# A change to a kernel

A Trainium2 kernel in raw Bass. Each change is traced through the code before it is run; then its result is given, and at the end why.

## The inputs

From the reference program:

~~~python
D_MODEL = 1024
BATCH = 1
SEQ = 1024
DEPTH = 2
D_MIX = D_MODEL
A_WIDTH = D_MIX // 2
A_GROUPS = 8
A_GDIM = A_WIDTH // A_GROUPS
CHUNK = 128
B_HEADS = 8
HEAD_DIM = (D_MIX - A_WIDTH) // B_HEADS
B_WIDTH = B_HEADS * HEAD_DIM
IDX_HEADS = 8
IDX_DIM = HEAD_DIM
TOPK_MAX = 256
Q_BLOCK = 128
ROPE_THETA = 10000.0
LN_EPS = 1e-5
ALPHA = (2.0 * DEPTH) ** 0.25
BETA = (8.0 * DEPTH) ** -0.25
SPLITS = (A_WIDTH, A_WIDTH, A_WIDTH, B_WIDTH, HEAD_DIM, HEAD_DIM, B_WIDTH,
          IDX_HEADS * IDX_DIM, IDX_DIM, IDX_HEADS)
D_IN = sum(SPLITS)
SPLIT_POINTS = tuple(int(p) for p in np.cumsum(SPLITS)[:-1])
DEPTH_2 = 1
GRID_W = 64
PLE_DIM = 256
ATT_HEADS = 8
ATT_KV_HEADS = 2
HEAD_DIM_2 = 128
DN_HEADS = 8
DN_DK = 128
DN_DV = 128
CONV_K = 5
CHUNK_2 = 64
EPS = 1e-6
ATT_W = ATT_HEADS * HEAD_DIM_2
KV_W = ATT_KV_HEADS * HEAD_DIM_2
DN_KW = DN_HEADS * DN_DK
DN_VW = DN_HEADS * DN_DV
_drawn_inputs = setup_inputs
def setup_inputs(seed=0):
    out = dict(first_inputs(seed))
    for name, value in second_inputs(seed + 1).items():
        if name != "x":
            out[name + "_2"] = value
    return out
def setup_inputs(seed=0):
    import zlib
    import numpy as np
    out = dict(_drawn_inputs(seed))
    spreads = {}
    factors = {'v_norm_g': 8.0,
     'v_norm_b': 8.0,
     'b_spatial': 8.0,
     'norm_pre_2': 2.885,
     'q_norm_2': 8.0,
     'k_norm_2': 8.0,
     'dn_norm_2': 21.26,
     'norm_post_2': 13.985,
     'ple_norm_2': 18.176}
    for name, (base, spread) in spreads.items():
        noise = np.random.default_rng([zlib.crc32(name.encode()), seed]).standard_normal(out[name].shape)
        drawn = base * np.exp(spread * noise) if base else spread * noise
        out[name] = __import__('jax').numpy.asarray(drawn.astype(out[name].dtype))
    for name, factor in factors.items():
        out[name] = (out[name] * factor).astype(out[name].dtype)
    return out
~~~

## The kernel

This version passes the check below. Parts that the changes do not touch are left out, as marked.

~~~python
from contextlib import ExitStack
import numpy as np
import concourse.bass as bass
from concourse import mybir
F32 = mybir.dt.float32
F32R = mybir.dt.float32r
I32 = mybir.dt.int32
U32 = mybir.dt.uint32
ALU = mybir.AluOpType
ACT = mybir.ActivationFunctionType
AX = mybir.AxisListType.X
P = 128
SEQ = 1024
D = 1024
NT = SEQ // P
KC = D // P
HALF = 512
DEPTH = 2
A_W = 512
GROUPS = 8
GD = A_W // GROUPS
HEADS = 8
# ... lines 23 to 76 left out
class Core:
    def __init__(self, nc, t, keep):
        self.nc, self.t, self.keep, self.n = nc, t, keep, 0
        self.sems = []
        self.out_stored = [nc.alloc_semaphore(f"out_stored{i}") for i in range(3)]
        self.ps = keep.enter_context(nc.psum_tensor("psum", [P, 8, HALF], F32))
    def sem(self, name):
        self.n += 1
        self.sems.append(self.nc.alloc_semaphore(f"{name}_{self.n}"))
        return self.sems[-1]
# ... lines 87 to 91 left out
    def sb(self, ctx, name, shape, dt=F32, side="left"):
        self.n += 1
        return ctx.enter_context(self.nc.sbuf_tensor(name, shape, dt, side=side))
# ... lines 95 to 163 left out
class FirstTile:
    def __init__(self, k, ctx, l):
# ... lines 166 to 173 left out
        self.power = k.sb(ctx, f"power_first_{l}", [P, 1], side="right")
        (self.s_x, self.s_w, self.s_st, self.s_mv, self.s_pow, self.s_rstd, self.s_xn, self.s_xT, self.s_hf) = (
# ... lines 176 to 184 left out
    def stats(self, dve):
        dve.wait_ge(self.s_x, 16)
        for i in range(2):
            dve.bn_stats(self.st[:, i, :], self.x[:, i * HALF:(i + 1) * HALF]).then_inc(self.s_st, 1)
        dve.wait_ge(self.s_st, 2)
        dve.bn_aggr(self.mv[:, :], self.st[:, :, :]).then_inc(self.s_mv, 1)
    def rstd(self, pool):
        pool.memset(self.power[:, :], -0.5).then_inc(self.s_pow, 1)
        pool.wait_ge(self.s_mv, 1)
        pool.tensor_scalar(self.rs[:, :], self.mv[:, 1:2], LN_EPS, None, ALU.add).then_inc(self.s_pow, 1)
        pool.wait_ge(self.s_pow, 2)
        pool.tensor_tensor(self.rs[:, :], self.rs[:, :], self.power[:, :], ALU.pow).then_inc(self.s_rstd, 1)
# ... lines 197 to 211 left out
class InputsAhead:
    def __init__(self, k, ctx):
# ... lines 214 to 220 left out
        self.power = k.sb(ctx, "fpow_ahead", [P, 1], side="right")
        (self.s_np, self.s_sx, self.s_pow, self.s_rx, self.s_xn, self.s_xT, self.s_hf, self.s_hi, self.s_lo, self.s_st,
# ... lines 223 to 252 left out
    def rstd(self, pool, n):
        if n == 0:
            pool.memset(self.power[:, :], -0.5).then_inc(self.s_pow, 1)
        pool.wait_ge(self.s_sx, n + 1)
        pool.tensor_scalar(self.rs[:, n:n + 1], self.ss[:, n:n + 1], 1.0 / D, EPS, ALU.mult, ALU.add).then_inc(self.s_pow, 1)
        pool.wait_ge(self.s_pow, n + 2)
        pool.tensor_tensor(self.rs[:, n:n + 1], self.rs[:, n:n + 1], self.power[:, :], ALU.pow).then_inc(self.s_rx, 1)
# ... lines 260 to 275 left out
    def split(self, dve):
        dve.wait_ge(self.s_hi, 1)
        dve.tensor_tensor(self.hs0[:, 1], self.hf[:, :].rearrange("p (c q) -> p c q", q=P), self.hs0[:, 0].bitcast(F32),
                          ALU.subtract).then_inc(self.s_lo, 1)
    def store_h(self, sp):
        sp.wait_ge(self.s_hf, 1)
        sp.dma_start(self.k.t["hTd"][:, :, 0:P], self.hf[:, :].rearrange("p (c q) -> p c q", q=P)).then_inc(self.s_st, 16)
def stage_conditioning(k, first):
    nc, t, ps = k.nc, k.t, k.ps
    with ExitStack() as ctx:
# ... lines 286 to 298 left out
        block = ctx.enter_context(nc.Block())
# ... lines 300 to 365 left out
def stage_index_inputs(k, l, x_in, h, first):
    nc, t, ps = k.nc, k.t, k.ps
    XB = 2
    with ExitStack() as ctx:
# ... lines 370 to 377 left out
        power = k.sb(ctx, f"power_{l}", [P, 1])
# ... lines 379 to 388 left out
        s_mm, s_rope, s_rT, s_out, s_ch, s_pow = (k.sem(n) for n in
                                                  ("projected", "roped", "ropedT", "kept", "dve_chain", "pow_chain"))
        s_hf, s_hi, s_lo = k.sem("hT_float"), k.sem("hT_hi"), k.sem("hT_lo")
# ... lines 392 to 398 left out
        block = ctx.enter_context(nc.Block())
# ... lines 400 to 417 left out
        def _(pool):
            pool.memset(power[:, :], -0.5).then_inc(s_pow, 1)
            pool.wait_ge(s_pow, 1)
            cd.clear(pool)
            def split_hT(n):
                pool.wait_ge(s_hi, n + 1)
                tk = slice(n * P, (n + 1) * P)
                pool.tensor_tensor(h.hT[:, 1, :, tk], hf[n % 2], h.hT[:, 0, :, tk].bitcast(F32),
                                   ALU.subtract).then_inc(s_lo, 1)
            for n in range(1, NT):
                pool.wait_ge(s_mv, n)
                pool.tensor_scalar(rstd[:, n:n + 1], mv[:, n, 1:2], LN_EPS, None, ALU.add).then_inc(s_pow, 1)
                pool.wait_ge(s_pow, n + 1)
                pool.tensor_tensor(rstd[:, n:n + 1], rstd[:, n:n + 1], power[:, :], ALU.pow).then_inc(s_rstd, 1)
# ... lines 432 to 434 left out
        def _(pe):
# ... lines 436 to 445 left out
            def project(n):
# ... lines 447 to 462 left out
                mm.then_inc(s_mm, 1)
# ... lines 464 to 481 left out
        def _(act):
            def modulate(n):
                act.wait_ge(s_xT, n)
                if n >= 2:
                    act.wait_ge(s_mm, n - 1)
                    act.wait_ge(s_lo, n - 1)
# ... lines 488 to 513 left out
        def _(dve):
# ... lines 515 to 524 left out
            def rope(n):
                dve.wait_ge(s_mm, n + 1)
# ... lines 527 to 564 left out
                if n:
                    gather(n - 1, 1)
                    rope(n - 1)
                    gather(n - 1, 2)
# ... lines 569 to 575 stand in the diff
    SCORED = NB * HEADS
    CHUNKS = (Q0, V0, ZA0, U0, ZB0)
    OWN = NB - 2
    WIDE = SC_OFF[NB] - SC_OFF[OWN]
# ... lines 580 to 584 left out
    with ExitStack() as ctx:
        ring = h.qs[:, :, :].rearrange("p r (x n) -> p r x n", x=2)
        RING, STAGING, LEAD, TMP = HEADS, 3, 2, 4
        PRE_RING, PRE, PRE_TILES, LAG = 4, KC, NT // 2, 5
        SLICES = len(CHUNKS) * KC
        pre = k.sb(ctx, f"prering_{l}", [P, PRE_RING, 2, HALF], F32R)
        stg = [k.sb(ctx, f"stg{i}_{l}", [P, HALF]) for i in range(STAGING)]
        tmp = [k.sb(ctx, f"ptmp{i}_{l}", [P, HALF]) for i in range(TMP)]
# ... lines 593 to 608 left out
        s_w = [k.sem(f"w_loaded{i}") for i in range(STAGING)]
        s_st = [k.sem(f"stored{i}") for i in range(TMP)]
        s_hi, s_lo, s_used, s_mm, s_ev, s_pre = (k.sem(n) for n in (
            "w_hi", "w_lo", "slice_used", "projected", "evacuated", "early_slice_used"))
# ... lines 613 to 619 stand in the diff
            c, kc = divmod(j, KC)
            if kc < KC - 1:
                eng.wait_ge(s_used, c * (KC - 1) + kc + 1)
            else:
                eng.wait_ge(s_mm, NT * (c + 1))
        def bank(m):
            return ps[:, (m + PRE_TILES) % NT, :]
        @block.sync
        def _(sp):
            w = t["w_in"][l].rearrange("(k p) n -> p k n", p=P)
            for n in range(PRE + SLICES):
                c, kc = place(n)
                if n >= STAGING:
                    sp.wait_ge(s_lo, n - STAGING + 1)
                sp.dma_start(stg[n % STAGING][:, :], w[:, kc, CHUNKS[c]:CHUNKS[c] + HALF]).then_inc(s_w[n % STAGING], 16)
        @block.tensor
        def _(pe):
            def early(q):
                kc, r = divmod(q, 3 * PRE_TILES)
                m, x = divmod(r, 3)
                if r == 0:
                    pe.wait_ge(s_lo, kc + 1)
# ... lines 642 to 645 left out
                if kc == KC - 1:
                    if x == 2:
                        mm.then_inc(s_mm, 1)
                elif r == 3 * PRE_TILES - 1:
                    mm.then_inc(s_pre, 1)
            n = 0
            for i in BLOCKS:
                keys = (i + 1) * P
                for hd in range(HEADS):
# ... lines 655 to 662 left out
                    if n >= LAG:
                        early(2 * (n - LAG))
                        early(2 * (n - LAG) + 1)
                    n += 1
            for q in range(2 * (SCORED - LAG), PRE * 3 * PRE_TILES):
                early(q)
            pe.wait_ge(s_relu, SCORED)
            for j in range(SLICES):
                c, kc = divmod(j, KC)
                pe.wait_ge(s_lo, PRE + j + 1)
                w_hi, w_lo = ring[:, j % RING, 0, :], ring[:, j % RING, 1, :]
                for m in range(0 if c else PRE_TILES, NT):
                    if kc == 0 and c:
                        pe.wait_ge(s_ev, (c - 1) * NT + m + 1)
                    if CHUNKS[c] == ZB0:
# ... lines 678 to 686 left out
                    if kc == KC - 1:
                        mm.then_inc(s_mm, 1)
# ... lines 689 to 691 left out
        def _(act):
            def w_hi(n):
                act.wait_ge(s_w[n % STAGING], 16 * (n // STAGING + 1))
                if n < PRE:
# ... lines 696 to 698 left out
                else:
                    j = n - PRE
# ... lines 701 to 706 left out
            def store(u):
                c, m = divmod(u, NT)
                act.wait_ge(s_ev, u + 1)
                if CHUNKS[c] == ZB0:
# ... lines 711 to 714 left out
                act.dma_start(dst, tmp[u % TMP][:, :]).then_inc(s_st[u % TMP], 16)
            def evacuate(units):
                for u in units:
                    c, m = divmod(u, NT)
                    act.wait_ge(s_mm, u + 1)
                    if u >= TMP:
                        act.wait_ge(s_st[u % TMP], 16 * (u // TMP))
                    act.activation(tmp[u % TMP][:, :], bank(m),
                                   ACT.Silu if CHUNKS[c] in (ZA0, ZB0) else ACT.Copy).then_inc(s_ev, 1)
# ... lines 724 to 731 left out
            for i in BLOCKS:
                keys = (i + 1) * P
                for hd in range(HEADS):
# ... lines 735 to 740 left out
                    if n % (SCORED // PRE) == 1:
                        w_hi(n // (SCORED // PRE))
                    n += 1
            for j in range(SLICES):
                w_hi(PRE + j)
                if j == PRE_TILES - 1:
                    evacuate(range(PRE_TILES))
                if j >= LEAD and (j - LEAD) % KC == KC - 1:
                    c = (j - LEAD) // KC
                    evacuate(range(c * NT if c else PRE_TILES, (c + 1) * NT))
                for r in range(ROUNDS_AT.get(j, 0)):
# ... lines 752 to 759 stand in the diff
            def w_lo(n):
                pool.wait_ge(s_hi, n + 1)
                if n < PRE:
                    dst = pre[:, n % PRE_RING]
                else:
                    dst = ring[:, (n - PRE) % RING]
                pool.tensor_tensor(dst[:, 1, :], stg[n % STAGING][:, :], dst[:, 0, :].bitcast(F32),
                                   ALU.subtract).then_inc(s_lo, 1)
# ... lines 768 to 795 left out
            for n in range(PRE):
                w_lo(n)
            r = 0
            for j in range(SLICES):
                w_lo(PRE + j)
# ... lines 801 to 814 left out
        def _(dve):
# ... lines 816 to 884 left out
            dve.wait_ge(s_rest, 1)
            finish(own)
            dve.wait_ge(s_found, 1)
            dve.tensor_scalar(cand[:, OWN:NB].bitcast(I32), whigh[:, :], -1.0, 32768.0, ALU.mult, ALU.add)
# ... lines 889 to 895 stand in the diff
    TILE = (1, 2, 3, 4, 5, 6, 7, 0)
    VT = NT // 2
    scale = float(HD ** -0.5)
    VALUE_SLOTS = 3
    ROWS = GH // 2 * P
    with ExitStack() as ctx:
# ... lines 902 to 908 left out
        nm = k.sb(ctx, f"nm_{l}", [P, N])
        rs = k.sb(ctx, f"rs_{l}", [P, N])
        ri = k.sb(ctx, f"ri_{l}", [P, N])
        gq = [k.sb(ctx, f"gq{i}_{l}", [P, HALF]) for i in range(2)]
# ... lines 913 to 922 stand in the diff
        st = k.sb(ctx, f"gst_{l}", [P, VT, 6])
        mv = k.sb(ctx, f"gmv_{l}", [P, 2, VT, 2])
        rstd = k.sb(ctx, f"grstd_{l}", [P, 2, VT])
        power = k.sb(ctx, f"gpow_{l}", [P, VT])
# ... lines 927 to 929 left out
        s_in, s_hi, s_lo, s_mv, s_rstd, s_vc, s_vg, s_vn, s_uz, s_wm, s_mix, s_pow = (k.sem(n) for n in (
            "inputs", "q_hi", "q_lo", "mean_var", "rstd", "v_centred", "v_scaled", "v_normed", "u_times_z", "w_masked",
            "mixed", "power"))
        s_q = [k.sem(f"q_loaded{i}") for i in range(2)]
        s_zb = [k.sem(f"zb_loaded{i}") for i in range(2)]
        s_za = [k.sem(f"za_loaded{i}") for i in range(2)]
# ... lines 936 to 942 stand in the diff
            return n // HEADS + 2 if n % HEADS == 6 and n // HEADS + 2 < NT else None
        def y_after(n):
            i, hd = divmod(n, HEADS)
# ... lines 946 to 961 left out
        def _(sp):
            def load_q(m):
                if m >= 2:
                    sp.wait_ge(s_lo, m - 1)
                sp.dma_start(gq[m % 2][:, :], t["pj"][0, :, TILE[m], :]).then_inc(s_q[m % 2], 16)
            def load_zb(i):
                if i >= 2:
                    sp.wait_ge(s_y, 2 * (i - 1))
                cols = slice(TILE[i] * P, (TILE[i] + 1) * P)
                sp.dma_start(zb[i % 2][:, :, :], t["pj_zbT"][:, :, cols]).then_inc(s_zb[i % 2], 16)
            def load_za(m):
                if m >= 2:
                    sp.wait_ge(s_uz, m - 1)
                sp.dma_start(za[m % 2][:, :], t["pj"][2, :, m, :]).then_inc(s_za[m % 2], 16)
            def load_v(b):
                if b:
                    sp.wait_ge(s_mix, 4 * b)
                sp.dma_start(gv[:, :, :], t["pj"][1, :, VT * b:VT * (b + 1), :]).then_inc(s_v, 16)
            def load_u(b):
                if b:
                    sp.wait_ge(s_T, y_turn(VT * b - 1) + 1)
                sp.dma_start(uz[:, :, :], t["pj"][3, :, VT * b:VT * (b + 1), :]).then_inc(s_u, 16)
            def store_b(i):
                sp.wait_ge(s_y, 2 * (i + 1))
                cols = slice(TILE[i] * P, (TILE[i] + 1) * P)
                sp.dma_start(t["yTd"][:, 4:8, cols], yb[i % 2][:, :, :]).then_inc(s_bst[i % 2], 16)
# ... lines 988 to 1002 stand in the diff
            load_za(1)
# ... lines 1004 to 1010 stand in the diff
                    if i + 1 < NT:
                        load_zb(i + 1)
                if i in (2, 5):
# ... lines 1014 to 1029 left out
        def _(pe):
# ... lines 1031 to 1054 left out
            def turn_q(m):
                pe.wait_ge(s_lo, m + 1)
# ... lines 1057 to 1083 left out
            def values(v, slot):
# ... lines 1085 to 1087 left out
                    pe.wait_ge(s_pT, turn_at[GH * v + 3] + len(parts(v // 2)))
                for kb in range(slot * (i + 1) // VALUE_SLOTS, (slot + 1) * (i + 1) // VALUE_SLOTS):
                    for b in range(2):
                        mm = pe.matmul(ps[HD * b:HD * (b + 1), 6, 0:ROWS], h.val[:, kb, b, :], pT[v % 2][:, kb, b, :, :],
# ... lines 1092 to 1102 stand in the diff
                if n + AHEAD < N:
                    scores(n + AHEAD)
                if values_after(n) is not None:
                    values(*values_after(n))
# ... lines 1107 to 1116 left out
        def _(act):
# ... lines 1118 to 1151 left out
            for n in range(N):
                if n + AHEAD - 1 < N:
                    exps(n + AHEAD - 1)
                keep_probs(n)
                if q_after(n) is not None:
                    keep_q(q_after(n))
                if y_after(n) is not None:
# ... lines 1159 to 1165 stand in the diff
                                   sq[m % 2][:, :, 0, :], ALU.subtract).then_inc(s_lo, 1)
            def variance(b):
                pool.wait_ge(s_mv, b + 1)
                pool.tensor_scalar(rstd[:, b, :], mv[:, b, :, 1], LN_EPS, None, ALU.add).then_inc(s_pow, 1)
                pool.wait_ge(s_pow, b + 2)
                pool.tensor_tensor(rstd[:, b, :], rstd[:, b, :], power[:, :], ALU.pow).then_inc(s_rstd, 1)
            def scale_v(m):
                pool.wait_ge(s_vc, m + 1)
                pool.tensor_tensor(gv[:, m % VT, :], gv[:, m % VT, :], vg[:, 0, :], ALU.mult).then_inc(s_vg, 1)
                pool.wait_ge(s_vg, m + 1)
# ... lines 1176 to 1181 stand in the diff
            for i in range(NT):
                if i + 2 < NT:
                    low(i + 2)
# ... lines 1185 to 1190 left out
        def _(dve):
# ... lines 1192 to 1245 left out
            def v_stats(b, j):
                dve.wait_ge(s_v, 16 * (b + 1))
# ... lines 1248 to 1256 left out
            def times_z(b, j):
                m = VT * b + j
                dve.wait_ge(s_u, 16 * (b + 1))
                dve.wait_ge(s_za[m % 2], 16 * (m // 2 + 1))
                dve.tensor_tensor(uz[:, j, :], uz[:, j, :], za[m % 2][:, :], ALU.mult).then_inc(s_uz, 1)
            rope_products(0)
# ... lines 1263 to 1268 stand in the diff
            for n in range(AHEAD):
                mask(n)
            dve.wait_ge(s_in, 64)
            for n in range(N):
                i, hd = divmod(n, HEADS)
                if n + AHEAD < N:
                    mask(n + AHEAD)
                if n % GH == GH - 1:
                    invert(n // GH)
                if n >= 2 * GH and n % GH == 0:
# ... lines 1279 to 1293 left out
def stage_first_output(k, l, x_in, x_out, first, ahead):
    nc, t, ps = k.nc, k.t, k.ps
    with ExitStack() as ctx:
# ... lines 1297 to 1299 left out
        LEAD, SLOTS = 3, 4
# ... lines 1301 to 1314 left out
        power = k.sb(ctx, f"opow_{l}", [P, 1])
        s_gb, s_mm, s_g, s_mv, s_rstd, s_pow, s_o, s_ch = (k.sem(n) for n in (
            "gb_loaded", "projected", "gated", "mean_var", "rstd", "pool_chain", "done",
            "dve_chain"))
        s_x = [k.sem(f"x_loaded{i}") for i in range(2)]
        s_st = [k.sem(f"x_stored{i}") for i in range(3)]
        block = ctx.enter_context(nc.Block())
        @block.sync
        def _(sp):
# ... lines 1324 to 1341 left out
            for n in range(NT + 1):
# ... lines 1343 to 1350 left out
                if n:
                    sp.wait_ge(s_o, n)
                    sp.dma_start(x_out[(n - 1) * P:n * P, :], zb[(n - 1) % 3][:, :]).then_inc(s_st[(n - 1) % 3], 16)
                if first and n == 3:
                    sp.wait_ge(s_st[0], 16)
                    first.load_x(sp, x_out)
                    first.load_w(sp)
                if ahead and n == 3:
                    sp.wait_ge(s_st[0], 16)
# ... lines 1360 to 1364 left out
                if ahead and n == 4:
                    sp.wait_ge(s_st[1], 16)
# ... lines 1367 to 1370 left out
            for i in range(3):
                sp.wait_ge(s_st[i], 16 * len(range(i, NT, 3)))
            if ahead:
                sp.wait_ge(ahead.s_st, 16)
        @block.tensor
        def _(pe):
            def part(n, kc):
# ... lines 1378 to 1382 left out
                if kc == KC - 1:
                    mm.then_inc(s_mm, 1)
# ... lines 1385 to 1403 left out
        def _(act):
            def y_hi(n):
                act.wait_ge(s_yl[n % YF], 16 * (n // YF + 1))
                if n >= YS:
                    act.wait_ge(s_mm, n - YS + 1)
# ... lines 1409 to 1428 left out
        def _(pool):
            pool.memset(power[:, :], -0.5).then_inc(s_pow, 1)
# ... lines 1431 to 1436 left out
            for n in range(NT):
# ... lines 1438 to 1440 left out
                pool.tensor_scalar(rstd[:, n:n + 1], mv[:, n, 1:2], LN_EPS, None, ALU.add).then_inc(s_pow, 1)
                pool.wait_ge(s_pow, n + 2)
                pool.tensor_tensor(rstd[:, n:n + 1], rstd[:, n:n + 1], power[:, :], ALU.pow).then_inc(s_rstd, 1)
# ... lines 1444 to 1451 left out
        def _(dve):
# ... lines 1453 to 1457 left out
            for n in range(NT + 1):
# ... lines 1459 to 1464 left out
                if n < NT:
                    z = zb[n % 3]
                    if n >= 3:
                        dve.wait_ge(s_st[n % 3], 16 * (n // 3))
                    dve.wait_ge(s_mm, n + 1)
# ... lines 1470 to 1488 left out
def stage_attention_inputs(k, a, ahead):
    nc, t, ps = k.nc, k.t, k.ps
    NH = HALF // D2
    CH = 3
# ... lines 1493 to 1496 left out
    SLICES, STAGING = CH * KC, 4
    with ExitStack() as ctx:
# ... lines 1499 to 1516 left out
        power = k.sb(ctx, "fpow", [P, NH])
        (s_in, s_sx, s_rx, s_xn, s_xT, s_hf, s_hi, s_lo, s_whi, s_wlo, s_mm, s_sq, s_v, s_sum, s_rh, s_cd, s_rp, s_rT,
         s_kept, s_ch, s_pow) = (k.sem(n) for n in (
# ... lines 1520 to 1524 left out
        s_st = [k.sem(f"h_stored{i}") for i in range(2)]
        block = ctx.enter_context(nc.Block())
# ... lines 1527 to 1533 left out
        def _(sp):
# ... lines 1535 to 1546 left out
            def store_h(n):
                sp.wait_ge(s_hf, n)
                sp.dma_start(t["hTd"][:, :, n * P:(n + 1) * P], hf[n % 2][:, :, :]).then_inc(s_st[n % 2], 16)
# ... lines 1550 to 1554 left out
            sp.dma_start(wn[:, 0, :], t["q_norm_2"].to_broadcast([P, D2])).then_inc(s_in, 16)
            sp.dma_start(wn[:, 1, :], t["k_norm_2"].to_broadcast([P, D2])).then_inc(s_in, 16)
            sp.dma_start(rope[:, :, :, :], t["c_rope"]).then_inc(s_in, 16)
            store_h(1)
            for v in range(KC + STAGING, SLICES):
# ... lines 1560 to 1566 left out
            for i in range(2):
                sp.wait_ge(s_st[i], 16 * len(range(1, NT)[(i + 1) % 2::2]))
        @block.gpsimd
        def _(pool):
            pool.memset(power[:, :], -0.5).then_inc(s_pow, 1)
            pool.wait_ge(s_pow, 1)
            done = [1]
            def rsqrt(dst, src, size, pw, sem):
                pool.tensor_scalar(dst, src, 1.0 / size, EPS, ALU.mult, ALU.add).then_inc(s_pow, 1)
                done[0] += 1
                pool.wait_ge(s_pow, done[0])
                pool.tensor_tensor(dst, dst, pw, ALU.pow).then_inc(sem, 1)
            def rstd_x(n):
                pool.wait_ge(s_sx, n - 1)
                rsqrt(rx[:, n:n + 1], ssx[:, n:n + 1], D, power[:, 0:1], s_rx)
            def rstd_heads(u):
                pool.wait_ge(s_sum, u + 1)
                rsqrt(rh[:, u, :], ssh[:, u, :], D2, power[:, :], s_rh)
# ... lines 1585 to 1590 left out
            for v in range(KC, SLICES):
# ... lines 1592 to 1606 left out
        def _(pe):
# ... lines 1608 to 1618 left out
            for u, (n, c) in enumerate(UNITS):
                if n:
                    pe.wait_ge(s_lo, n)
# ... lines 1622 to 1629 left out
                mm.then_inc(s_mm, 1)
# ... lines 1631 to 1639 left out
        def _(act):
# ... lines 1641 to 1646 left out
            def scale_h(n):
                act.wait_ge(s_xT, n)
                if n >= 3:
                    act.wait_ge(s_lo, n - 2)
                    act.wait_ge(s_st[n % 2], 16 * ((n - 1) // 2))
# ... lines 1652 to 1660 left out
            def squares(u):
                n, c = UNITS[u]
                act.wait_ge(s_mm, u + 1)
# ... lines 1664 to 1666 left out
                if c == 0:
                    act.activation(a.v[:, n, :], ps[:, 2 + u % 3, KVH * D2:], ACT.Copy).then_inc(s_v, 1)
            def keep_turned(n):
                act.wait_ge(s_rT, n + 1)
                if n == NT - 2:
                    act.wait_ge(s_wlo, SLICES - KC)
# ... lines 1673 to 1704 left out
        def _(dve):
# ... lines 1706 to 1709 left out
            def split_h(n):
                dve.wait_ge(s_hf, n)
                if n >= 2:
                    dve.wait_ge(s_mm, last(n - 2) + 1)
                dve.tensor_copy(hs[n % 2][:, 0], hf[n % 2][:, :, :]).then_inc(s_hi, 1)
                dve.wait_ge(s_hi, n)
                dve.tensor_tensor(hs[n % 2][:, 1], hf[n % 2][:, :, :], hs[n % 2][:, 0].bitcast(F32),
                                  ALU.subtract).then_inc(s_lo, 1)
# ... lines 1718 to 1727 left out
            dve.wait_ge(s_in, 48)
            for u, (n, c) in enumerate(UNITS):
# ... lines 1730 to 1743 left out
                if c == 0:
                    dve.wait_ge(s_v, kv_units(u))
# ... lines 1746 to 1764 left out
def stage_dense_attention(k, a, branch):
# ... lines 1766 to 1770 left out
    with ExitStack() as ctx:
# ... lines 1772 to 1781 left out
        s_qk, s_nm, s_exp, s_ri, s_row, s_rk, s_T, s_pT, s_lo, s_pv, s_o, s_ch = (k.sem(n) for n in (
# ... lines 1783 to 1788 left out
        block = ctx.enter_context(nc.Block())
# ... lines 1790 to 1798 left out
        def _(pe):
# ... lines 1800 to 1813 left out
            def turn(n):
                pe.wait_ge(s_exp, n + 1)
                for c in range(2):
                    u = 2 * n + c
                    if u >= 2:
                        pe.wait_ge(s_lo, u - 1)
# ... lines 1820 to 1832 left out
            def values(m, piece):
                if piece == 0:
                    pe.wait_ge(s_lo, 2 * G * (m + 1))
# ... lines 1836 to 1923 left out
        def _(dve):
# ... lines 1925 to 1933 left out
            def keep_low(n):
                for c in range(2):
                    dve.wait_ge(s_pT, 2 * n + c + 1)
                    dst = pT[n // G % 2][:, :, 4 * c:4 * c + 4, n % G, :]
                    dve.tensor_tensor(dst[:, 1], ps[:, 4 + c, :].rearrange("p (b q) -> p b q", b=4),
                                      dst[:, 0].bitcast(F32), ALU.subtract).then_inc(s_lo, 1)
# ... lines 1940 to 1971 left out
class MixAhead:
    TILES = 3
# ... lines 1974 to 1977 left out
def stage_branch(k, yT, w_branch, gate_off, silu_off, mix_out, y_in=None, mix_in=None, ahead=None, conv=None, first=None):
# ... lines 1979 to 1982 left out
    RING, STAGING, LEAD, TMP, U = 4, 3, 2, 3, 8
    SLICES = len(kinds) * KC
    DONE = 1 if first else 0
    with ExitStack() as ctx:
# ... lines 1987 to 1995 left out
        s_hi, s_lo, s_hhi, s_hlo, s_yhi, s_ylo = (k.sem(n) for n in ("w_hi", "w_lo", "hT_hi", "hT_lo", "y_hi", "y_lo"))
        s_used, s_mm, s_act, s_sm, s_in, s_mul, s_add, s_st = (k.sem(n) for n in (
            "slice_used", "projected", "activated", "silu_used", "mix_loaded", "multiplied", "mixed", "stored"))
        s_chi, s_clo = k.sem("conv_hi_ahead"), k.sem("conv_lo_ahead")
        block = ctx.enter_context(nc.Block())
        def loads(n, ring):
            return 16 * (n // ring + 1 - (1 if first and n % ring == 0 else 0))
        def wait_slice(eng, n):
# ... lines 2004 to 2006 left out
            else:
                eng.wait_ge(s_mm, U * (c + 1))
        @block.sync
        def _(sp):
            win = t["w_in_2"][0].rearrange("(k p) n -> p k n", p=P)
            wbr = w_branch[0].rearrange("(k p) n -> p k n", p=P)
            for n in range(DONE, SLICES):
# ... lines 2014 to 2019 left out
                if n >= STAGING + DONE:
                    sp.wait_ge(s_lo, n - STAGING + 1 - DONE)
# ... lines 2022 to 2034 left out
                if mix_in is not None and c == GATED and kc == KC - 1:
                    sp.wait_ge(s_ylo, KC)
                    sp.dma_start(yT[:, :, :], mix_in).then_inc(s_in, 16)
            if ahead:
                for half in range(2):
                    n = SLICES + half
                    sp.wait_ge(s_lo, n - STAGING + 1)
# ... lines 2042 to 2044 left out
            for f in range(KC):
                sp.wait_ge(s_add, 2 * f + 2)
                sp.dma_start(mix_out[:, f, kept:], mixT[:, f, kept:]).then_inc(s_st, 16)
            sp.wait_ge(s_st, 16 * KC)
        @block.tensor
        def _(pe):
            for n in range(SLICES):
# ... lines 2052 to 2056 left out
                if n >= DONE:
                    pe.wait_ge(s_lo, n + 1 - DONE)
                w = ring[:, n % RING] if n >= DONE else first.w[:, :, :]
                w_hi, w_lo = w[:, 0, :], w[:, 1, :]
                for m in range(U):
# ... lines 2062 to 2071 left out
                    if kc == KC - 1:
                        mm.then_inc(s_mm, 1)
# ... lines 2074 to 2076 left out
        def _(act):
            def activate(c):
                what, part = kinds[c]
                for m in range(U):
                    u = c * U + m
                    f, half = divmod(m, 2)
                    act.wait_ge(s_mm, u + 1)
                    if what == "silu":
                        if u >= TMP:
                            act.wait_ge(s_sm, u - TMP + 1)
                        act.activation(tmp[u % TMP][:, :], ps[:, m, :], ACT.Silu).then_inc(s_act, 1)
# ... lines 2088 to 2110 left out
        def _(pool):
            for n in range(DONE, SLICES):
# ... lines 2113 to 2122 left out
                pool.tensor_tensor(ring[:, n % RING, 1, :], stg[n % STAGING][:, :], ring[:, n % RING, 0, :].bitcast(F32),
                                   ALU.subtract).then_inc(s_lo, 1)
            if ahead:
                for half in range(2):
# ... lines 2127 to 2129 left out
                    pool.tensor_tensor(ahead.w0[:, 1, at], stg[n % STAGING][:, :], ahead.w0[:, 0, at].bitcast(F32),
                                       ALU.subtract).then_inc(s_lo, 1)
        @block.vector
        def _(dve):
# ... lines 2134 to 2138 left out
            for u in range(2 * U):
# ... lines 2140 to 2144 left out
                dve.tensor_tensor(dst, dst, tmp[u % TMP][:, :], ALU.mult).then_inc(s_sm, 1)
# ... lines 2146 to 2155 left out
            for u in range(2 * U):
# ... lines 2157 to 2168 left out
                dve.wait_ge(s_mm, GATED * U + u + 1)
# ... lines 2170 to 2174 left out
                else:
                    dve.tensor_tensor(dst, ps[:, u % U, :], dst, ALU.mult).then_inc(s_mul, 1)
                    dve.wait_ge(s_mul, u + 1)
                    dve.wait_ge(s_in, 16)
# ... lines 2179 to 2230 left out
def stage_conv(k, hg, hs, d, sc, ahead):
# ... lines 2232 to 2234 left out
    with ExitStack() as ctx:
        decays = hg == 0
        BASE = 2 if ahead else 0
        CHUNKS = list(range(1, KC)) if ahead else list(range(KC))
# ... lines 2239 to 2242 left out
        ws = [k.sb(ctx, f"cws{i}_{hg}", [P, 2, KC, D2], F32R) for i in range(2)]
# ... lines 2244 to 2269 left out
        power = k.sb(ctx, f"cpow_{hg}", [P, NT])
# ... lines 2271 to 2279 left out
        block = ctx.enter_context(nc.Block())
        @block.sync
        def _(sp):
# ... lines 2283 to 2304 left out
            for i, kc in enumerate(CHUNKS):
                if not ahead and kc == 1:
                    load_w(1)
                if i >= STAGING:
                    sp.wait_ge(s_hlo[CHUNKS[i - STAGING] % 2], low_count(CHUNKS[i - STAGING]))
# ... lines 2310 to 2314 left out
                if kc == 3:
                    sp.dma_start(taps5[:, :, :], t["conv_w_2"][0].rearrange("c (x n) -> c x n", x=3)
                                 [:, :, hg * HG * D2:(hg + 1) * HG * D2]).then_inc(s_in, 16)
# ... lines 2318 to 2336 left out
        def _(pe):
            ident = k.cst[:, C_ID:C_ID + P]
            def part(u, kc):
# ... lines 2340 to 2348 left out
                if kc == KC - 1:
                    mm.then_inc(s_mm, 1)
# ... lines 2351 to 2456 left out
        def _(act):
# ... lines 2458 to 2467 left out
            def evacuate(c):
                if c >= 2:
                    act.wait_ge(s_cv, c - 1)
                for half in range(2):
                    u = 2 * c + half
                    act.wait_ge(s_mm, u + 1)
# ... lines 2474 to 2558 left out
        def _(pool):
            pool.memset(power[:, :], -0.5).then_inc(s_pc, 1)
# ... lines 2561 to 2579 left out
            for c in range(1, C + 1):
# ... lines 2581 to 2586 left out
                if 0 <= h < HG:
# ... lines 2588 to 2590 left out
                    pool.tensor_tensor(rk[:, h, :], rk[:, h, :], power[:, :], ALU.pow).then_inc(s_rk, 1)
# ... lines 2592 to 2697 left out
def stage_delta(k, hg, d, sc):
# ... lines 2699 to 2701 left out
    with ExitStack() as ctx:
# ... lines 2703 to 2725 left out
        power = k.sb(ctx, f"dpow_{hg}", [P, 2, HG])
# ... lines 2727 to 2739 left out
        block = ctx.enter_context(nc.Block())
# ... lines 2741 to 3299 left out
def stage_mix_out(k, x3, wg, kept):
    nc, t, ps = k.nc, k.t, k.ps
    THREE = ((0, 0), (0, 1), (1, 0))
    LEAD, SLOTS, STAGING, SLICES = kept.TILES, 4, 3, 2 * KC
    FIRST = 2
    with ExitStack() as ctx:
# ... lines 3306 to 3313 left out
        power = k.sb(ctx, "mpow", [P, 1])
        s_np, s_mhi, s_mlo, s_whi, s_wlo, s_mm, s_ss, s_rs, s_y, s_x3, s_pc = (k.sem(n) for n in (
# ... lines 3316 to 3320 left out
        block = ctx.enter_context(nc.Block())
        def slice_of(v):
            dst, v = (w, v - FIRST) if v < SLICES else (wg, v - SLICES)
# ... lines 3324 to 3326 left out
        def _(sp):
# ... lines 3328 to 3331 left out
            def load_w(v):
                name = "w_out_2" if v < SLICES else "w_ple_gate_2"
                kc, half = divmod(v % SLICES, 2)
# ... lines 3335 to 3341 left out
            for v in range(FIRST, SLICES):
                load_w(v)
                if v == SLICES // 2:
                    load_mix(LEAD)
            sp.dma_start(np_[:, :], t["norm_post_2"].to_broadcast([P, D])).then_inc(s_np, 16)
            for n in range(2, NT):
# ... lines 3348 to 3350 left out
                if n >= 5:
                    for v in range(SLICES + 4 * (n - 5), SLICES + 4 * (n - 4)):
# ... lines 3353 to 3355 left out
            for v in range(2 * SLICES - 4, 2 * SLICES):
                load_w(v)
        @block.tensor
        def _(pe):
            def part(n, kc, half):
# ... lines 3361 to 3365 left out
                if half == 1 and kc == KC - 1:
                    mm.then_inc(s_mm, 1)
# ... lines 3368 to 3373 left out
            pe.wait_ge(s_wlo, SLICES - FIRST)
# ... lines 3375 to 3385 left out
        def _(act):
            def mix_hi(n):
                act.wait_ge(s_mix, 16 * (n - LEAD + 1))
                act.wait_ge(s_mm, n - LEAD + 1)
# ... lines 3390 to 3394 left out
            def square(n):
                act.wait_ge(s_mm, n + 1)
# ... lines 3397 to 3400 left out
            for v in range(FIRST, SLICES):
                w_hi(v)
            for n in range(NT):
# ... lines 3404 to 3406 left out
                if 2 <= n < 6:
                    for v in range(SLICES + 4 * (n - 2), SLICES + 4 * (n - 1)):
                        w_hi(v)
        @block.gpsimd
        def _(pool):
            pool.memset(power[:, :], -0.5).then_inc(s_pc, 1)
# ... lines 3413 to 3416 left out
            for v in range(FIRST, SLICES):
                w_lo(v)
            for n in range(NT):
# ... lines 3420 to 3422 left out
                pool.tensor_tensor(rs[:, n:n + 1], rs[:, n:n + 1], power[:, :], ALU.pow).then_inc(s_rs, 1)
                if 2 <= n < 6:
                    for v in range(SLICES + 4 * (n - 2), SLICES + 4 * (n - 1)):
# ... lines 3426 to 3443 left out
def stage_ple(k, x3, wg):
# ... lines 3445 to 3447 left out
    with ExitStack() as ctx:
# ... lines 3449 to 3458 left out
        power = k.sb(ctx, "ppow", [P, 1])
# ... lines 3460 to 3463 left out
        s_st = k.out_stored
        block = ctx.enter_context(nc.Block())
# ... lines 3466 to 3468 left out
        def _(sp):
# ... lines 3470 to 3472 left out
            for n in range(NT):
                sp.wait_ge(s_o, n + 1)
                sp.dma_start(t["out"][0, n * P:(n + 1) * P, :], m[n % 3][:, :]).then_inc(s_st[n % 3], 16)
            for i in range(3):
                sp.wait_ge(s_st[i], 16 * len(range(i, NT, 3)))
# ... lines 3478 to 3548 left out
        def _(pool):
            pool.memset(power[:, :], -0.5).then_inc(s_pc, 1)
            pool.wait_ge(s_whi, 1)
            pool.tensor_tensor(wp[:, 1], wst[:, :, :], wp[:, 0].bitcast(F32), ALU.subtract).then_inc(s_wlo, 1)
            for n in range(NT):
# ... lines 3554 to 3556 left out
                pool.tensor_tensor(rs[:, n:n + 1], rs[:, n:n + 1], power[:, :], ALU.pow).then_inc(s_rs, 1)
        @block.vector
        def _(dve):
# ... lines 3560 to 3574 left out
            for n in range(NT + 1):
                if n < NT:
                    dve.wait_ge(s_sg, n + 1)
                    dve.wait_ge(s_e, n + 1)
                    if n >= 3:
                        dve.wait_ge(s_st[n % 3], 16 * (n // 3))
# ... lines 3581 to 3590 left out
class Store:
    pass
def build(nc, t):
    keep = ExitStack()
    with keep:
# ... lines 3596 to 3599 left out
        with ExitStack() as first:
# ... lines 3601 to 3605 left out
            early = ExitStack()
            tile0 = FirstTile(k, early, 0)
            stage_conditioning(k, tile0)
            for l in range(DEPTH):
                x_in = t["x"][0] if l == 0 else t["x1"]
# ... lines 3611 to 3623 stand in the diff
                else:
                    tile0, inputs = None, InputsAhead(k, early)
                stage_first_output(k, l, x_in, t["x1"] if l == 0 else t["x2"], tile0, inputs)
            k.recycle_semaphores()
        second_block(k, inputs, early)
def second_block(k, inputs, early):
    t = k.t
    with ExitStack() as att:
        a = Store()
        with ExitStack() as qkv:
# ... lines 3634 to 3638 left out
            early.close()
# ... lines 3640 to 3645 left out
    mixing = ExitStack()
    with ExitStack() as delta:
        d = Store()
# ... lines 3649 to 3654 left out
        with ExitStack() as heads:
# ... lines 3656 to 3660 left out
            for hg in range(DH // HG):
                with ExitStack() as early:
                    sc = Scan(k, early, hg)
                    with ExitStack() as conv:
                        hs = k.sb(conv, f"hTs_{hg}", [P, 2, KC, SEQ], F32R)
                        stage_conv(k, hg, hs, d, sc, conv_ahead if hg == 0 else None)
                    with ExitStack() as scan:
# ... lines 3668 to 3673 left out
    with ExitStack() as out:
# ... lines 3675 to 3677 left out
        mixing.close()
        stage_ple(k, x3, wg)
_INS = ["x", "c", "positions", "w_ada", "b_ada", "w_in", "v_norm_g", "v_norm_b", "w_spatial", "b_spatial",
# ... lines 3681 to 3703 left out
~~~

## The check

Each version is built for the chip and then run in the instruction-level simulator with its race detector on. The run must end, and the outputs must be finite and agree with the reference within bounds. A version can fail by a data race, a semaphore race, a deadlock, NaN or inf, wrong values, a read of memory that it has not written, or a refusal by the build. The simulator fills memory that was never written with NaN and refuses most reads of bytes that still belong to an earlier tile. The race detector takes semaphore waits and drains, with what follows from them, as order. Queue order serves between TensorE's matmuls and transposes, except in the row-tile case below; on another engine it does not order a compute instruction's write after an earlier compute instruction's read, whatever the distance. It also counts as data races, when nothing orders them, two engines on one PSUM bank and 32-partition quadrant, reads included; two matmuls from different row tiles of one tiling mode into one bank and quadrant; and two Pool instructions in which different Q7 cores both read or both write the same 16 partitions, the cores being counted from each operand's start partition. A wait on an engine's compute instruction covers its earlier compute instructions. Most reads of SBUF or PSUM bytes last written under another tensor's name are refused, padding included.

## Change 1, to the kernel above

~~~diff
--- before.py
+++ after.py
@@ -569,7 +569,7 @@
             for x in range(3):
                 gather(NT - 1, x)
             rope(NT - 1)
-def stage_select(k, l, h):
+def stage_select(k, l, h, block):
     nc, t, ps = k.nc, k.t, k.ps
     BLOCKS = range(FREE_BLOCKS, NT)
     NB = len(BLOCKS)
@@ -613,7 +613,6 @@
         s_key, s_rest, s_found, s_pc = (k.sem(n) for n in ("keys_ready", "low_used", "wide_found", "pool_chain"))
         s_bias = [k.sem(f"wide_bias{b}") for b in range(2)]
         s_cnt = [k.sem(f"wide_counted{b}") for b in range(2)]
-        block = ctx.enter_context(nc.Block())
         def place(n):
             return (0, n) if n < PRE else divmod(n - PRE, KC)
         def wait_slice(eng, j):
@@ -752,8 +751,6 @@
                     count_wide(FIRST_ROUND[j] + r)
             evacuate(range((len(CHUNKS) - 1) * NT, len(CHUNKS) * NT))
             store(len(CHUNKS) * NT - 1)
-            for i in range(TMP):
-                act.wait_ge(s_st[i], 16 * (len(CHUNKS) * NT // TMP))
         @block.gpsimd
         def _(pool):
             link = chainer(pool, s_pc)
@@ -889,7 +886,12 @@
             link(dve.tensor_scalar(kept[:, OWN:NB].bitcast(I32), wlow[:, :], -1.0, 0.5, ALU.mult, ALU.add))
             link(dve.tensor_tensor(cur[:, OWN:NB], cand[:, OWN:NB], kept[:, OWN:NB], ALU.bitwise_or))
             finish(range(OWN, NB))
-def stage_attend(k, l, h):
+        done = Store()
+        done.s_mm, done.early, done.all = s_mm, PRE_TILES, NT * len(CHUNKS)
+        done.s_lo, done.slices = s_lo, PRE + SLICES
+        done.s_ev, done.s_st, done.TMP = s_ev, s_st, TMP
+    return done
+def stage_attend(k, l, h, block, done):
     nc, t, ps = k.nc, k.t, k.ps
     N = NT * HEADS
     PM, AHEAD, GH = 5, 4, 4
@@ -913,10 +915,10 @@
         sq = [k.sb(ctx, f"gsq{i}_{l}", [P, HEADS, 2, HD]) for i in range(2)]
         cosq = k.sb(ctx, f"gcos_{l}", [P, HEADS, 2, HD // 2])
         sinq = k.sb(ctx, f"gsin_{l}", [P, HEADS, 2, HD // 2])
+        za = [k.sb(ctx, f"gza{i}_{l}", [P, HALF]) for i in range(2)]
+        ws = k.sb(ctx, f"ws_{l}", [P, GROUPS, P])
         gv = k.sb(ctx, f"gv_{l}", [P, VT, HALF])
         uz = k.sb(ctx, f"guz_{l}", [P, VT, HALF])
-        za = [k.sb(ctx, f"gza{i}_{l}", [P, HALF]) for i in range(2)]
-        ws = k.sb(ctx, f"ws_{l}", [P, GROUPS, P])
         wmT = k.sb(ctx, f"wmT_{l}", [P, GROUPS, P])
         bs = k.sb(ctx, f"bs_{l}", [P, GROUPS])
         vg = k.sb(ctx, f"vg_{l}", [P, 2, A_W])
@@ -936,7 +938,6 @@
         s_v, s_u = k.sem("v_loaded"), k.sem("u_loaded")
         s_bst = [k.sem(f"y_b_stored{i}") for i in range(2)]
         s_ast = [k.sem(f"y_a_stored{i}") for i in range(2)]
-        block = ctx.enter_context(nc.Block())
         def parts(p):
             return [range(a, min(a + 4, TILE[p] + 1)) for a in range(0, TILE[p] + 1, 4)]
         def q_after(n):
@@ -988,15 +989,23 @@
             def store_a(m):
                 sp.wait_ge(s_pT, y_turn(m) + 1)
                 sp.dma_start(t["yTd"][:, 0:4, m * P:(m + 1) * P], ya[m % VT][:, :, :]).then_inc(s_ast[m % 2], 16)
+            sp.wait_ge(done.s_mm, done.early)
+            for i in range(done.TMP):
+                sp.wait_ge(done.s_st[i], 16 * (NT // done.TMP))
             load_q(0)
             load_q(1)
+            sp.wait_ge(done.s_lo, done.slices)
             sp.dma_start(ws[:, :, :], t["w_spatial"][l].rearrange("g t s -> t g s")).then_inc(s_in, 16)
+            load_q(2)
+            sp.wait_ge(done.s_mm, done.all)
+            for i in range(done.TMP):
+                sp.wait_ge(done.s_st[i], 16 * (done.all // done.TMP))
+            load_zb(0)
+            load_zb(1)
             sp.dma_start(bs[:, :], t["b_spatial"][l].rearrange("g t -> t g"),
                          allow_slow_non_contiguous=True).then_inc(s_in, 16)
             sp.dma_start(vg[:, 0, :], t["v_norm_g"][l:l + 1, :].to_broadcast([P, A_W])).then_inc(s_in, 16)
             sp.dma_start(vg[:, 1, :], t["v_norm_b"][l:l + 1, :].to_broadcast([P, A_W])).then_inc(s_in, 16)
-            load_zb(0)
-            load_zb(1)
             load_v(0)
             load_u(0)
             load_za(0)
@@ -1004,7 +1013,7 @@
             for i in range(NT):
                 if i == 4:
                     load_v(1)
-                if i + 2 < NT:
+                if i and i + 2 < NT:
                     load_q(i + 2)
                 if i:
                     store_b(i - 1)
@@ -1092,11 +1101,13 @@
                                        start=(kb == 0), stop=(kb == i))
                     if kb == i:
                         mm.then_inc(s_pv, 1)
+            pe.wait_ge(done.s_ev, done.all - NT + 2)
             turn_q(0)
-            pe.wait_ge(s_in, 64)
+            pe.wait_ge(s_in, 16)
             for q in range(2):
                 turn(2 + q, [ws[:, g, :] for g in range(4 * q, 4 * q + 4)])
             turn_q(1)
+            pe.wait_ge(done.s_ev, done.all)
             for n in range(AHEAD):
                 scores(n)
             for n in range(N):
@@ -1159,7 +1170,6 @@
                     keep_y(y_after(n))
         @block.gpsimd
         def _(pool):
-            pool.memset(power[:, :], -0.5).then_inc(s_pow, 1)
             def low(m):
                 pool.wait_ge(s_hi, m + 1)
                 pool.tensor_tensor(sq[m % 2][:, :, 1, :].bitcast(F32R), gq[m % 2][:, :].rearrange("p (h d) -> p h d", h=HEADS),
@@ -1176,6 +1186,7 @@
                 pool.tensor_tensor(gv[:, m % VT, :], gv[:, m % VT, :], vg[:, 1, :], ALU.add).then_inc(s_vn, 1)
             low(0)
             low(1)
+            pool.memset(power[:, :], -0.5).then_inc(s_pow, 1)
             pool.wait_ge(s_pT, 4)
             pool.tensor_tensor(wmT[:, :, :], wmT[:, :, :], bc(k.cst[:, C_TRIF:C_TRIF + P], 1, GROUPS),
                                ALU.mult).then_inc(s_wm, 1)
@@ -1263,6 +1274,7 @@
             rope_sum(0)
             rope_products(1)
             rope_sum(1)
+            dve.wait_ge(done.s_mm, done.all)
             dve.memset(free_bias[:, :], 0.0)
             link(dve.engine_nop())
             link(dve.tensor_copy(free_bias[:, (FREE_BLOCKS - 1) * P:], k.cst[:, C_CAUS:C_CAUS + P]))
@@ -3611,13 +3623,16 @@
                 k.layer = l
                 with ExitStack() as layer:
                     h = Layer(k, layer)
+                    joined = ExitStack()
                     with ExitStack() as projecting:
                         h.hT = k.sb(projecting, f"hT_{l}", [P, 2, KC, SEQ], F32R)
                         h.kis = k.sb(projecting, f"kis_{l}", [P, 2, SEQ], F32R)
                         stage_index_inputs(k, l, x_in, h, tile0)
                         early.close()
-                        stage_select(k, l, h)
-                    stage_attend(k, l, h)
+                        block = joined.enter_context(k.nc.Block())
+                        done = stage_select(k, l, h, block)
+                    stage_attend(k, l, h, block, done)
+                    joined.close()
                 k.recycle_semaphores()
                 if l + 1 < DEPTH:
                     tile0, inputs = FirstTile(k, early, l + 1), None
~~~

### Trace

1. Hunks in order.
- `stage_select` takes `block` and no longer opens `nc.Block()`.
- ACT's closing waits on `s_st[i]` are removed.
- `done` carries `s_mm`, `early` = 4, `all` = 40, `s_lo`, `slices` = 8 + 40 = 48, `s_ev`, `s_st`, `TMP` = 4.
- `stage_attend` takes `block` and `done`; `za` and `ws` are allocated before `gv` and `uz`; its own Block is removed.
- SP: new waits on `done.s_mm`, `done.s_st`, `done.s_lo`; `load_q(2)` is hoisted; the `zb` loads move up; the loop skips `load_q` at i = 0.
- PE: waits `done.s_ev` 34 and 40; the `s_in` wait goes from 64 to 16.
- Pool: `memset(power)` moves after `low(1)`.
- DVE: waits `done.s_mm` 40 before `memset(free_bias)`.
- `build`: one Block over both stages; `projecting` (`hT`, `kis`) closes between them.

2. What goes with the removed block. The boundary between the stages disappears, while `stage_select`'s ExitStack and `projecting` still close before `stage_attend` allocates. Attend tensors therefore reuse the bytes of `hT` (2·8·1024·4 = 65536 B), `kis` (8192 B), `pre` (16384 B), `stg` (3 × 2048 B), `tmp` (4 × 2048 B) and some of the left-out select tensors. Only waits now order those reuses, the `pj` round trip and the PSUM banks.

3. The `pj` round trip. `store(u)` increments `s_st[u % 4]` by 16. Chunk 0 (Q0) is u = 0..7, two stores per semaphore, and SP waits `16 * (NT // done.TMP)` = 32. All 40 stores give 10 per semaphore, 160, and SP waits `16 * (40 // 4)` = 160 before `load_zb`, `load_v`, `load_u`, `load_za`. Can 32 be met by a mix with store u + 4? `evacuate` waits `s_st[u % TMP] >= 16 * (u // TMP)` before the activation, and `store` waits `s_ev` after it, so each semaphore has one DMA in flight. `load_q(0..2)` read `t["pj"][0, ...]` only, which the wait for 32 covers. The waits for 160 also replace ACT's removed waits.

4. SP progress. SP issues all 48 weight loads first. `s_mm` reaches 4 with the early tiles, 8 at j = 7 and 40 at the end; `s_lo` reaches 8 + 40 = 48. None of these needs a later SP instruction. `load_q(2)` waits on attend's `s_lo >= 1`, that is `low(0)`, which waits `s_hi >= 1`. The producer of `s_hi` is left out. If it is ACT or DVE, its first trip comes before any dependency on the later SP loads as far as printed, since q tiles 0 and 1 and `ws` are issued already. With m = 2 hoisted and the loop running i = 1..5 for m = 3..7, all eight loads remain.

5. The `s_in` wait on PE. Increments of `s_in` in attend: `ws`, `bs`, `vg[:, 0]`, `vg[:, 1]`, 16 each, 64 in all, which matches the old wait. The new line is `pe.wait_ge(s_in, 16)`, meant for `ws` alone. Can other increments meet it? The Trainium skill (DMA: Bandwidth & Descriptors) states that completion is not FIFO per issuing engine, that the sequencer posts 16 − k at once, and that two DMAs in flight on one semaphore can fill each other's count. So 16 is safe only if `bs` cannot be issued before this wait has passed or before `ws` has completed.

6. What stands between the `ws` DMA and the `bs` DMA on SP: `load_q(2)`, the wait `done.s_mm >= 40`, the waits `done.s_st >= 160`, `load_zb(0)`, `load_zb(1)`. SP itself never waits on `s_in`.
- `done.s_mm` and `done.s_st` belong to the select stage and precede PE's attend code. They say nothing about PE's `s_in` wait.
- `load_zb(i)` waits only for `i >= 2`, so these two calls have no wait.
- `load_q(2)` waits `s_lo >= 1`, from `low(0)`, from `s_hi >= 1`. PE's order is `turn_q(0)`, which itself waits `s_lo >= 1`, then `wait_ge(s_in, 16)`. So `s_lo >= 1` is reached before PE arrives at the `s_in` wait and cannot depend on it.
- Could `s_hi >= 1` follow from `ws`? `low(0)` reads `gq[0]` and `sq[0]`, the q path; DVE's printed `s_in` wait is the one for 64, after `rope_sum(1)`, and that cannot precede `s_lo >= 1` without a cycle through `load_q(2)`.

Nothing printed orders the increments of `bs` and the two `vg` loads after PE's wait or after `ws` completes. In time, `ws` is issued at slice 48, well before the last stores finish, so it has probably landed; but no semaphore edge says so. The wait for 16 can be met by `ws`, by `bs`, or by a mix. That is a wait that different increments can meet.

7. Consequence for data. If the wait is attributed to `ws`, the transposes `turn(2 + q, [ws[:, g, :] ...])` are ordered after the load. If not, they race with it. The ambiguous wait precedes these reads in PE's stream.

8. PSUM banks. `bank(m)` = (m + 4) % 8. The last chunk is u = 32..39; `s_ev >= 34` frees m = 0, 1, banks 4 and 5. `turn(2 + q, ...)` runs before the wait for 40; its body and the bank `turn_q` uses are left out. If the first argument is a turn counter with bank 4 + (count % 2), the wait for 34 fits; if it names banks 2 and 3, they hold m = 6, 7 and would need 40. This stays open. From `scores` onward `s_ev >= 40` covers all eight banks.

9. SBUF reuse. `gq` loads start after `s_mm >= 4` and the Q stores, which suits bytes read last by score or early matmuls (`kis`, `pre`), not `hT`. `ws` is written after `s_lo >= 48`, which covers Pool's last read of `stg`. The sizes allocated before `gq` (lines 902 to 908) are left out, so offsets cannot be formed. `sq`, `cosq`, `sinq` are written early by left-out lines; the same gap applies. `free_bias` is written after `s_mm >= 40`, covering PE's reads of `hT`.

10. Pool's `memset(power)`. It now follows `low(1)`. `variance(0)` waits `s_pow >= 2`: memset 1 plus `tensor_scalar` 1, both needed; `variance(1)` waits 3. Counts hold. The write of `power` onto reused bytes is ordered through `low(1)`'s wait on `s_hi >= 2`; the bytes' earlier owner is not printed.

11. Space. No tensor is added; the select tensors are freed before attend allocates, as before. No new operand kinds appear. Semaphore allocation is unchanged.

12. Weighing. The printed lines show one fault: `pe.wait_ge(s_in, 16)` on a semaphore with four DMA producers, three of them unordered against that wait. It exists on every schedule as a missing edge. The SBUF reuse of step 9 and the banks of step 8 could raise a data race earlier, but they rest on left-out lines. A pass remains possible if the detector judges only the moment of the wait, when `ws` may be the sole landed DMA, though PE arrives there after 34 evacuations, close to when `bs` is issued. The forecast is a semaphore race on `s_in`, with a data race second.

Verdict before the run: it fails with a semaphore race (chance of passing: 22 in 100).

### Result

The version failed with a semaphore race.

~~~text
SemaphoreRace: SP (I-4256) increments semaphore 188:inputs_198 from 16 to 32 and is not ordered after PE (I-4350)'s wait for it >= 16, which can be met by SP (I-4246) (incremented it to 16) and also by this update: on hardware the wait may pass after either.
~~~

## Trying a fix

Step 6 found this fault. SP (I-4246) is the `ws` load, which raises `inputs` to 16; SP (I-4256) is the `bs` load, which raises it to 32. PE (I-4350) is `pe.wait_ge(s_in, 16)`. The repair must order `bs` and both `vg` loads after `ws` has landed.

~~~diff
--- before.py
+++ after.py
@@ -1003,4 +1003,5 @@
             load_zb(0)
             load_zb(1)
+            sp.wait_ge(s_in, 16)
             sp.dma_start(bs[:, :], t["b_spatial"][l].rearrange("g t -> t g"),
                          allow_slow_non_contiguous=True).then_inc(s_in, 16)
~~~

SP's wait for 16 can be met only by `ws`, since no other `s_in` load has been issued by then. The three later loads are therefore ordered after the increments PE counts, and the total stays 64 for DVE. No cycle arises, because `ws` is already in flight. The remaining risk is a hidden data race from the joined Block, in reused SBUF or PSUM banks whose lines are left out; a pass is somewhat more likely than not. Chance of passing: 62 in 100.

The patched version passed the check.

The run confirms that holding `bs` and both `vg` loads until `ws` has landed cures the race; it was not run on a chip. The shared semaphore and its total of 64 stay. SP can no longer overlap those loads, or the `v`, `u` and `za` loads behind them, with `ws`. The words "must order" before the patch are too strong: a semaphore for `ws` alone, with DVE's wait and any left-out wait for 64 lowered to 48, needs no such order.

## Why change 1 failed

A wait for at least a count is safe only if each increment it did not count, and by which it can also be met in place of one it counted, comes after the wait, or after the increments it counted. The Trainium skill (DMA: Bandwidth & Descriptors) gives the reason: DMA completion is not first-in-first-out per issuing engine. Before the change, PE waited for the sum of all four loads. A chip is exposed too: PE could transpose a partly landed `ws`; likely rarely.

The trace in hindsight. Steps 5 and 6 decided it. One remark in step 6 is false: `done.s_st` at 160 does not precede PE's attend code, since of the select stage's counts PE waits only for `done.s_ev` at 34 before `turn_q(0)`, and the last stores may end later; the conclusion stands, because those stores do not depend on PE's `s_in` wait. Step 4 (the producer of `s_hi`), the last bullet of step 6, and steps 8, 9 and 10 rested on left-out lines.

The second suspicion, a data race on PSUM banks under `turn(2 + q, ...)` or on reused SBUF bytes, is settled for the checker: the patched version keeps those lines, adds only a wait on SP before `bs`, and no race was reported. The doubt in step 12 is settled too: the detector flagged the later increment although `ws` had already brought the count to 16.

To carry over. When a wait asks for less than the full total of a semaphore that several instructions increment, list every increment and check that each one not counted, by which the wait can also be met in place of a counted one, is ordered after that wait or after the counted increments; otherwise add such an order or give the intended instruction its own semaphore.
